# A change to a kernel

A Trainium2 kernel in Tile. Each change is traced through the code before it is run; then its result is given, and at the end why.

## The inputs

From the reference program:

~~~python
D_MODEL = 2048
BATCH = 1
SEQ = 512
DEPTH = 1
CHUNK = 64
Q_BLOCK = 128
SSM_WIDTH = 1024
SSM_GROUP = 16
SSM_GROUPS = SSM_WIDTH // SSM_GROUP
SSM_STATE = 64
ATTN_WIDTH = 1024
N_HEADS = 8
HEAD_DIM = ATTN_WIDTH // N_HEADS // 2
V_DIM = 2 * HEAD_DIM
IN_WIDTH = SSM_WIDTH + 3 * ATTN_WIDTH + 2 * D_MODEL
_FF_RAW = -(-8 * D_MODEL // 3)
D_FF = -(-_FF_RAW // 256) * 256
N_BUCKETS = 32
MAX_DISTANCE = 128
RMS_EPS = 1e-6
SUBLN_EPS = 1e-5
kernel_name = "hybrid_s5_diffattn_gated_block"
~~~

The reference program's inputs, by name, type and shape:

~~~text
x: float32 [1, 512, 2048]
norm1_w: float32 [1, 2048]
w_in: float32 [1, 2048, 8192]
lam_re: float32 [1, 64, 64]
lam_im: float32 [1, 64, 64]
log_step: float32 [1, 64]
ssm_b_re: float32 [1, 64, 64, 16]
ssm_b_im: float32 [1, 64, 64, 16]
ssm_c_re: float32 [1, 64, 16, 64]
ssm_c_im: float32 [1, 64, 16, 64]
ssm_d: float32 [1, 1024]
w_glu: float32 [1, 1024, 1024]
b_glu: float32 [1, 1024]
q_norm_w: float32 [1, 64]
k_norm_w: float32 [1, 64]
lambda_q1: float32 [1, 64]
lambda_k1: float32 [1, 64]
lambda_q2: float32 [1, 64]
lambda_k2: float32 [1, 64]
subln_w: float32 [1, 128]
w_proj_ssm: float32 [1, 1024, 2048]
w_proj_attn: float32 [1, 1024, 2048]
w_out: float32 [1, 2048, 2048]
rel_bias: float32 [32, 8]
norm2_w: float32 [1, 2048]
w_ffn_gate: float32 [1, 2048, 5632]
w_ffn_up: float32 [1, 2048, 5632]
w_ffn_down: float32 [1, 5632, 2048]
~~~

## The kernel

This version passes the check below. Parts that the changes do not touch are left out, as marked.

~~~python
import math
from contextlib import ExitStack, contextmanager
import concourse.bass as bass
import concourse.tile as tile
from concourse import mybir
from concourse.masks import make_identity
F32 = mybir.dt.float32
F32R = mybir.dt.float32r
I32 = mybir.dt.int32
AF = mybir.ActivationFunctionType
ALU = mybir.AluOpType
AX = mybir.AxisListType
PSUM = bass.MemoryType.PSUM
DRAM = bass.MemoryType.DRAM
P = 128
T = 512
D = 2048
NT = T // P
KD = D // P
SW = 1024
AW = 1024
DFF = 5632
NH = 8
NREL = 639
LAMBDA_INIT = 0.8 - 0.6 * math.exp(-0.3 * 0)
CK = 2
class Block:
    def __init__(self, ctx, tc, a):
        self.ctx, self.tc, self.nc, self.a = ctx, tc, tc.nc, a
        self.bands = [0, 10_000_000, 20_000_000]
        tc.cur_priority = self.bands[1]
        pool = lambda name, bufs, **kw: ctx.enter_context(tc.tile_pool(name=name, bufs=bufs, **kw))
        self.cst = pool("cst", 1)
        self.wp = pool("wp", 2)
        self.sl = pool("sl", 1)
        self.wk = pool("wk", 7)
        self.ps = pool("ps", 3, space=PSUM)
        self.dr = pool("dr", 1, space=DRAM)
        self.n = 0
    @contextmanager
    def band(self, i):
        old = self.tc.cur_priority
        self.tc.cur_priority = self.bands[i]
        yield
        self.bands[i] = self.tc.cur_priority
        self.tc.cur_priority = old
    def uid(self, s):
        self.n += 1
        return f"{s}_{self.n}"
    def work(self, shape=(P, T), dt=F32):
        return self.wk.tile(list(shape), dt, tag="wk", name=self.uid("wk"))
    def aux(self):
        return self.ps.tile([P, T], F32, tag="aux", bufs=3, name=self.uid("aux"))
    def slab(self, tag, shape, dt):
        return self.sl.tile(list(shape), dt, tag=tag, name=self.uid(tag))
    def constants(self):
        nc, a = self.nc, self.a
        self.ident = self.cst.tile([P, P], F32, name="ident")
        make_identity(nc, self.ident)
        self.mask = self.cst.tile([P, 4, 2, 16], F32, name="mask")
        nc.vector.memset(self.mask, 0.0)
        nc.vector.memset(self.mask[0:64, :, 0, :], 1.0)
        nc.vector.memset(self.mask[64:128, :, 1, :], 1.0)
        self.nmask = self.cst.tile([P, 4, 2, 16], F32, name="nmask")
        nc.vector.tensor_scalar(self.nmask, self.mask, -1.0, None, op0=ALU.mult)
        self.d_skip = self.cst.tile([P, SW // P], F32, name="d_skip")
        nc.sync.dma_start(self.d_skip, a["ssm_d"][0].rearrange("(t p) -> p t", p=P))
    def rsqrt(self, pool, v, n):
        nc = self.nc
        f = pool.tile([P, n], F32, tag=f"rs_f{n}", name=self.uid("rs"))
        yi = pool.tile([P, n], I32, tag=f"rs_i{n}", name=self.uid("rs"))
        t = pool.tile([P, n], F32, tag=f"rs_t{n}", name=self.uid("rs"))
        nc.vector.tensor_copy(f, v.bitcast(I32))
        nc.vector.tensor_scalar(yi, f, -0.5, 1597463007.0, op0=ALU.mult, op1=ALU.add)
        y = yi.bitcast(F32)
        for _ in range(3):
            nc.vector.tensor_tensor(t, y, y, op=ALU.mult)
            nc.vector.tensor_tensor(t, t, v, op=ALU.mult)
            nc.vector.tensor_scalar(t, t, -0.5, 1.5, op0=ALU.mult, op1=ALU.add)
            nc.vector.tensor_tensor(y, y, t, op=ALU.mult)
        return y
    def exp(self, pool, x, n):
        nc = self.nc
        new = lambda dt=F32: pool.tile([P, n], dt, name=self.uid("ex"))
# ... lines 85 to 111 left out
    def sincos(self, pool, th, n):
        nc = self.nc
        new = lambda: pool.tile([P, n], F32, name=self.uid("sc"))
        ts = nc.vector.tensor_scalar
        tt = nc.vector.tensor_tensor
        k, kh, r, q, z, sp, cp = new(), new(), new(), new(), new(), new(), new()
# ... lines 118 to 131 left out
        tt(sp, sp, z, op=ALU.mult)
        ts(sp, sp, -1.6666654611e-1, None, op0=ALU.add)
        tt(sp, sp, z, op=ALU.mult)
        tt(sp, sp, r, op=ALU.mult)
        tt(sp, sp, r, op=ALU.add)
# ... lines 137 to 143 left out
        f, f2, odd, even, sg = new(), new(), new(), new(), new()
# ... lines 145 to 151 left out
        tt(s, sp, even, op=ALU.mult)
# ... lines 153 to 155 left out
        tt(q, sp, odd, op=ALU.mult)
        tt(c, c, q, op=ALU.add)
        two = new()
        ts(two, f2, 4.0, None, op0=ALU.is_equal)
# ... lines 160 to 165 left out
    def s5_params(self):
        nc, a, tc = self.nc, self.a, self.tc
        NJ = 32
        keep = lambda name, shape=(P, NJ): self.cst.tile(list(shape), F32, name=name)
        ts, tt = nc.vector.tensor_scalar, nc.vector.tensor_tensor
        with tc.tile_pool(name="s5p", bufs=1) as pool:
            new = lambda: pool.tile([P, NJ], F32, name=self.uid("sp"))
            nat = pool.tile([NJ, 3, P], F32, name="s5nat")
            ls = pool.tile([NJ, 2], F32, name="s5ls")
            nc.sync.dma_start(nat[:, 0, :], a["lam_re"][0].rearrange("(j g) p -> j (g p)", g=2))
            nc.sync.dma_start(nat[:, 1, :], a["lam_im"][0].rearrange("(j g) p -> j (g p)", g=2))
            nc.sync.dma_start(ls, a["log_step"][0].rearrange("(j g) -> j g", g=2))
            nc.vector.tensor_copy(
                nat[:, 2, :].rearrange("j (g p) -> j g p", g=2), ls.unsqueeze(2).broadcast_to([NJ, 2, 64]))
            tp = self.aux()
            for i in range(3):
                nc.tensor.transpose(tp[:, i * NJ:(i + 1) * NJ], nat[:, i, :], self.ident[:NJ, :NJ])
            lr, li, lst = new(), new(), new()
            ts(lr, tp[:, 0:NJ], -1e-4, None, op0=ALU.min)
            nc.vector.tensor_copy(li, tp[:, NJ:2 * NJ])
            nc.vector.tensor_copy(lst, tp[:, 2 * NJ:3 * NJ])
# ... lines 187 to 215 left out
            tmp = pool.tile([P, NJ, 8], F32, name="s5tmp")
# ... lines 217 to 253 left out
    def s5_pools(self, stack):
        e = lambda name, bufs: stack.enter_context(self.tc.tile_pool(name=name, bufs=bufs))
        self.s5a = e("s5a", 1)
        self.s5w = e("s5w", 8)
        self.s5s = e("s5s", 8)
    def s5_weights(self, t):
# ... lines 260 to 262 left out
        br = pool.tile([P, 4, 16], F32, tag="br", name=self.uid("br"))
        bi = pool.tile([P, 4, 16], F32, tag="bi", name=self.uid("bi"))
        for dst, src in ((br, a["ssm_b_re"]), (bi, a["ssm_b_im"])):
# ... lines 266 to 268 left out
        bb = pool.tile([P, 2, 4, 16], F32, tag="bb", name=self.uid("bb"))
        q = pool.tile([P, 4, 16], F32, tag="bq", name=self.uid("bq"))
# ... lines 271 to 276 left out
        bh = pool.tile([P, 2, 4, 16], F32R, tag="bh", name=self.uid("bh"))
        bl = pool.tile([P, 2, 4, 16], F32, tag="bl", name=self.uid("bl"))
        nc.vector.tensor_copy(bh, bb)
        tt(bl, bb, bh.bitcast(F32), op=ALU.subtract)
        blk = pool.tile([P, 4, 2, 4, 32], F32, tag="blk", name=self.uid("blk"))
        for ri in range(2):
            for r in range(4):
                src = bh.bitcast(F32) if r % 2 == 0 else bl
                tt(blk[:, :, ri, r, :].rearrange("p q (g c) -> p q g c", g=2),
                   src[:, ri].unsqueeze(2).broadcast_to([P, 4, 2, 16]), self.mask, op=ALU.mult)
        BT = pool.tile([P, 4, 2, P], F32R, tag="BT", bufs=2, name=self.uid("BT"))
        for h in range(2):
            tp = self.aux()
            for q in range(2):
                for ri in range(2):
                    nc.tensor.transpose(tp[:, (2 * q + ri) * P:(2 * q + ri + 1) * P],
                                        blk[:, 2 * h + q, ri].rearrange("p r c -> p (r c)"), self.ident)
            nc.scalar.activation(BT[:, 2 * h:2 * h + 2].rearrange("p q r s -> p (q r s)"), tp, AF.Copy)
        cn = pool.tile([P, 2, 2, 64], F32, tag="cn", name=self.uid("cn"))
        for ri, src in enumerate((a["ssm_c_re"], a["ssm_c_im"])):
            for d in range(2):
                nc.gpsimd.dma_start(cn[:, ri, d, :], src[0, 8 * t:8 * t + 8].rearrange("g c p -> (g c) p"))
        CT = pool.tile([P, 2, P], F32, tag="CT", bufs=2, name=self.uid("CT"))
        tp = self.aux()
        for ri in range(2):
            nc.tensor.transpose(tp[:, ri * P:(ri + 1) * P], cn[:, ri].rearrange("p d s -> p (d s)"), self.ident)
            tt(CT[:, ri].rearrange("p (q g c) -> p q g c", q=4, g=2),
               tp[:, ri * P:(ri + 1) * P].rearrange("p (q g c) -> p q g c", q=4, g=2),
               self.mask if ri == 0 else self.nmask, op=ALU.mult)
        return BT, CT
    def s5_table(self, j):
        nc = self.nc
        c = self.s5w.tile([P, T], F32, tag="s5w", name=self.uid("c"))
        s = self.s5w.tile([P, T], F32, tag="s5w", name=self.uid("s"))
        nc.scalar.activation(c[:, 0:16], self.c16[:, j, :], AF.Copy)
        nc.scalar.activation(s[:, 0:16], self.s16[:, j, :], AF.Copy)
        for n, pc, ps, nps in self.pw:
            lo, hi = slice(0, n), slice(n, 2 * n)
            nc.scalar.activation(c[:, hi], c[:, lo], AF.Copy, scale=pc[:, j:j + 1])
            nc.scalar.activation(s[:, hi], s[:, lo], AF.Copy, scale=pc[:, j:j + 1])
            nc.vector.scalar_tensor_tensor(c[:, hi], s[:, lo], nps[:, j:j + 1], c[:, hi], op0=ALU.mult, op1=ALU.add)
            nc.vector.scalar_tensor_tensor(s[:, hi], c[:, lo], ps[:, j:j + 1], s[:, hi], op0=ALU.mult, op1=ALU.add)
        return c, s
    def s5_tile(self, t, u):
        nc = self.nc
        tt = nc.vector.tensor_tensor
        BT, CT = self.s5_weights(t)
        uh = self.s5w.tile([P, T], F32R, tag="s5w", name=self.uid("uh"))
        ul = self.s5w.tile([P, T], F32R, tag="s5w", name=self.uid("ul"))
        nc.scalar.activation(uh, u, AF.Copy)
        tt(ul, u, uh.bitcast(F32), op=ALU.subtract)
        ust = self.s5a.tile([P, 4, T], F32R, tag="ust", name=self.uid("ust"))
        for q in range(4):
            for r in range(4):
                nc.gpsimd.dma_start(ust[32 * r:32 * r + 32, q, :], (uh if r < 2 else ul)[32 * q:32 * q + 32, :])
        new = lambda: self.s5w.tile([P, T], F32, tag="s5w", name=self.uid("t"))
        states = []
        for q in range(4):
            j = 4 * t + q
            c, s = self.s5_table(j)
            bu = []
            for ri in range(2):
                b = self.aux()
                nc.tensor.matmul(b, BT[:, q, ri, :], ust[:, q, :], start=True, stop=True)
                bu.append(b)
            mag = self.mag[:, j:j + 1].broadcast_to([P, T])
            t1, t2 = new(), new()
            tt(t1, c, bu[0], op=ALU.mult)
# ... lines 345 to 352 left out
            sr = self.s5s.tile([P, T], F32, tag="s5s", name=self.uid("sr"))
            si = self.s5s.tile([P, T], F32, tag="s5s", name=self.uid("si"))
# ... lines 355 to 358 left out
            tt(t4, c, t3, op=ALU.mult)
            tt(si, si, t4, op=ALU.add)
            states.append((sr, si))
        y = self.aux()
        for ri in range(2):
            for q in range(4):
                nc.tensor.matmul(y[32 * q:32 * q + 32, :], CT[:, ri, 32 * q:32 * q + 32], states[q][ri],
                                 start=(ri == 0), stop=(ri == 1))
        nc.vector.scalar_tensor_tensor(u, u, self.d_skip[:, t:t + 1], y, op0=ALU.mult, op1=ALU.add)
    def wchunk(self, w, k0, c0):
        nc = self.nc
        with self.band(0):
            raw = self.wp.tile([P, CK, T], F32, tag="raw", bufs=3, name=self.uid("raw"))
            nc.sync.dma_start(raw, w[k0 * P:(k0 + CK) * P, c0:c0 + T].rearrange("(k p) c -> p k c", p=P))
            hi = self.wp.tile([P, CK, T], F32R, tag="whi", name=self.uid("whi"))
            lo = self.wp.tile([P, CK, T], F32R, tag="wlo", name=self.uid("wlo"))
            nc.scalar.activation(hi, raw, AF.Copy)
            nc.vector.tensor_tensor(lo, raw, hi.bitcast(F32), op=ALU.subtract)
        return hi, lo
    def linear(self, form, w, nk, c0, x, evac, k0=0):
        nc = self.nc
        acc = [self.ps.tile([P, T], F32, tag="lin", bufs=5, name=self.uid("lin")) for _ in range(4)]
        for kc in range(nk // CK):
            hi, lo = self.wchunk(w, k0 + kc * CK, c0)
            with self.band(2):
                for kk in range(CK):
                    k = kc * CK + kk
                    xh, xl = x(k)
                    for b in range(4):
                        bs = slice(b * P, (b + 1) * P)
                        if form == "A":
                            pairs = ((xh[:, bs], hi[:, kk, :]), (xh[:, bs], lo[:, kk, :]), (xl[:, bs], hi[:, kk, :]))
                        else:
                            pairs = ((hi[:, kk, bs], xh), (hi[:, kk, bs], xl), (lo[:, kk, bs], xh))
                        for i, (l, r) in enumerate(pairs):
                            nc.tensor.matmul(acc[b], l, r, start=(k == 0 and i == 0), stop=(k == nk - 1 and i == 2))
        for b in range(4):
            evac(b, acc[b])
    def split(self, hi, lo, x):
        self.nc.scalar.activation(hi, x, AF.Copy)
        self.nc.vector.tensor_tensor(lo, x, hi.bitcast(F32), op=ALU.subtract)
    def split_scaled(self, hi, lo, x, s):
        self.nc.scalar.activation(hi, x, AF.Copy, scale=s)
        self.nc.vector.scalar_tensor_tensor(lo, x, s, hi.bitcast(F32), op0=ALU.mult, op1=ALU.subtract)
    def column(self, name, src, n):
        t = self.cst.tile([P, n], F32, name=name)
        self.nc.sync.dma_start(t, src.rearrange("(k p) -> p k", p=P))
        return t
    def norm1(self):
        nc, a = self.nc, self.a
        x = a["x"][0].rearrange("(i p) d -> i p d", p=P)
        xs = [self.slab(tag, (P, 2, D), F32) for tag in ("s5", "s7")]
        for i in range(NT):
            nc.sync.dma_start(xs[i // 2][:, i % 2, :], x[i])
        w1 = self.column("norm1_w", a["norm1_w"][0], KD)
        self.hT = [(self.slab("s1", (P, 8, T), F32R), self.slab("s3", (P, 8, T), F32R)),
                   (self.slab("s2", (P, 8, T), F32R), self.slab("s4", (P, 8, T), F32R))]
        ss = self.cst.tile([P, NT, 4], F32, name="ss1")
        for i in range(NT):
            xi = xs[i // 2][:, i % 2, :]
            for c in range(4):
                nc.scalar.activation(self.work(), xi[:, c * T:(c + 1) * T], AF.Square, accum_out=ss[:, i, c:c + 1])
            v = self.cst.tile([P, 1], F32, name=f"v1_{i}")
            nc.vector.tensor_reduce(v, ss[:, i, :], op=ALU.add, axis=AX.X)
            nc.vector.tensor_scalar(v, v, 1.0 / D, 1e-6, op0=ALU.mult, op1=ALU.add)
            r = self.rsqrt(self.cst, v, 1)
            nc.vector.tensor_scalar(xi, xi, r, None, op0=ALU.mult)
        for k in range(KD):
            tp = self.aux()
            for i in range(NT):
                nc.tensor.transpose(tp[:, i * P:(i + 1) * P], xs[i // 2][:, i % 2, k * P:(k + 1) * P], self.ident)
            hi, lo = self.hT[k // 8]
            self.split_scaled(hi[:, k % 8, :], lo[:, k % 8, :], tp, w1[:, k:k + 1])
    def pair(self, parts):
        return lambda k: (parts[k // 8][0][:, k % 8, :], parts[k // 8][1][:, k % 8, :])
    def attn_consts(self):
        nc, a = self.nc, self.a
        c = lambda name, shape: self.cst.tile(list(shape), F32, name=name)
        self.qw, self.kw, self.sw = c("qw", (P, 1)), c("kw", (P, 1)), c("sw", (P, 1))
        for dst, src in ((self.qw, a["q_norm_w"]), (self.kw, a["k_norm_w"])):
# ... lines 439 to 441 left out
        nc.vector.tensor_scalar(self.qw, self.qw, 0.125, None, op0=ALU.mult)
        nc.vector.tensor_scalar(self.sw, self.sw, 1.0 - LAMBDA_INIT, None, op0=ALU.mult)
        self.nlam = c("nlam", (P, 1))
        self.strip = self.dr.tile([NH, P, 640], F32, name="strip")
        with self.tc.tile_pool(name="ac", bufs=1) as pool:
            lam = pool.tile([P, 4, 64], F32, name="lam4")
            for i, n in enumerate(("lambda_q1", "lambda_k1", "lambda_q2", "lambda_k2")):
                nc.gpsimd.dma_start(lam[:, i, :], a[n][0:1, :].broadcast_to([P, 64]))
            pr = pool.tile([P, 2, 64], F32, name="lampr")
            l4 = lam.rearrange("p (m q) d -> p m q d", q=2)
            nc.vector.tensor_tensor(pr, l4[:, :, 0, :], l4[:, :, 1, :], op=ALU.mult)
            sm = pool.tile([P, 2], F32, name="lamsm")
            nc.vector.tensor_reduce(sm, pr, op=ALU.add, axis=AX.X)
            e = self.exp(pool, sm, 2)
            nc.vector.tensor_tensor(self.nlam, e[:, 1:2], e[:, 0:1], op=ALU.subtract)
            nc.vector.tensor_scalar(self.nlam, self.nlam, -LAMBDA_INIT, None, op0=ALU.add)
            oh = pool.tile([32, 640], F32, name="onehot")
            rb = pool.tile([32, NH], F32, name="relb")
            nc.gpsimd.dma_start(oh, a["onehot"])
            nc.gpsimd.dma_start(rb, a["rel_bias"])
            row = pool.tile([NH, 640], F32, name="row")
            for c0 in (0, 320):
                tp = self.aux()
                nc.tensor.matmul(tp[:NH, :320], rb, oh[:, c0:c0 + 320], start=True, stop=True)
                nc.vector.tensor_copy(row[:, c0:c0 + 320], tp[:NH, :320])
            nc.gpsimd.dma_start(self.strip, row.unsqueeze(1).broadcast_to([NH, P, 640]))
    def attn_pools(self, stack):
        e = lambda name, bufs: stack.enter_context(self.tc.tile_pool(name=name, bufs=bufs))
        self.at = e("at", 2)
        self.aw = e("aw", 6)
    def awork(self, shape=(P, T)):
        return self.aw.tile(list(shape), F32, tag="aw", name=self.uid("aw"))
    def bias_tile(self, h):
        nc = self.nc
        t = self.at.tile([P, T], F32, tag="bias", bufs=4, name=self.uid("bias"))
        s = self.strip[h]
        nc.gpsimd.dma_start(t, bass.AP(tensor=s.tensor, offset=s.offset + 127, ap=[[639, P], [1, T]]))
        nc.vector.memset(t[0:64, 448:512], -1e30)
        return t
    def qk_evac(self, out, w):
        nc = self.nc
        def evac(i, ps):
            z = self.awork()
            with self.band(0):
                nc.scalar.activation(z, ps, AF.Copy)
            sq = self.awork()
            nc.scalar.activation(sq, z, AF.Square)
            v = self.at.tile([P, 8], F32, tag="v8", name=self.uid("v8"))
            nc.vector.tensor_reduce(v, sq.rearrange("p (g d) -> p g d", d=64), op=ALU.add, axis=AX.X)
            nc.vector.tensor_scalar(v, v, 1.0 / 64, 1e-6, op0=ALU.mult, op1=ALU.add)
            r = self.rsqrt(self.at, v, 8)
            nc.vector.tensor_tensor(z.rearrange("p (g d) -> p g d", d=64), z.rearrange("p (g d) -> p g d", d=64),
                                    r.unsqueeze(2).broadcast_to([P, 8, 64]), op=ALU.mult)
            tp = self.aux()
            for h in range(4):
                nc.tensor.transpose(tp[:, h * P:(h + 1) * P], z[:, h * P:(h + 1) * P], self.ident)
            nc.scalar.activation(out[:, :, i * P:(i + 1) * P], tp.rearrange("p (h t) -> p h t", h=4), AF.Copy, scale=w)
        return evac
    def attention(self, half, qT, kT, v, oT):
        nc = self.nc
        small = lambda n: self.at.tile([P, n], F32, tag=f"a{n}", bufs=4, name=self.uid("as"))
        bias = [self.bias_tile(4 * half + h) for h in range(4)]
        for i in range(NT):
            W = P * (i + 1)
            o = self.awork()
            for h in range(4):
                s, mx, z = [], small(2), small(2)
                for m in range(2):
                    ms = slice(64 * m, 64 * m + 64)
                    sp = self.aux()
                    nc.tensor.matmul(sp[:, :W], qT[ms, h, i * P:(i + 1) * P], kT[ms, h, 0:W], start=True, stop=True)
                    sb = self.awork()
                    nc.vector.tensor_tensor_reduce(sb[:, :W], sp[:, :W], bias[h][:, T - W:T], 1.0, -3.0e38,
                                                   op0=ALU.add, op1=ALU.max, accum_out=mx[:, m:m + 1])
                    s.append(sb)
                nc.vector.tensor_scalar(mx, mx, -1.0, None, op0=ALU.mult)
                for m in range(2):
                    nc.scalar.activation(s[m][:, :W], s[m][:, :W], AF.Exp, bias=mx[:, m:m + 1], accum_out=z[:, m:m + 1])
                rz = small(2)
                nc.vector.reciprocal(rz, z)
                nc.vector.tensor_tensor(rz[:, 1:2], rz[:, 1:2], self.nlam, op=ALU.mult)
                nc.vector.tensor_scalar(s[0][:, :W], s[0][:, :W], rz[:, 0:1], None, op0=ALU.mult)
                nc.vector.scalar_tensor_tensor(s[0][:, :W], s[1][:, :W], rz[:, 1:2], s[0][:, :W], op0=ALU.mult, op1=ALU.add)
                tp = self.aux()
                for kt in range(i + 1):
                    nc.tensor.transpose(tp[:, kt * P:(kt + 1) * P], s[0][:, kt * P:(kt + 1) * P], self.ident)
                pT = s[1]
                nc.scalar.activation(pT[:, :W], tp[:, :W], AF.Copy)
                op = self.aux()
                for kt in range(i + 1):
                    nc.tensor.matmul(op[:, :P], pT[:, kt * P:(kt + 1) * P],
                                     v[:, kt, (4 * half + h) * P:(4 * half + h + 1) * P], start=(kt == 0), stop=(kt == i))
                nc.scalar.activation(o[:, h * P:(h + 1) * P], op[:, :P], AF.Copy)
            sq = self.awork()
            nc.scalar.activation(sq, o, AF.Square)
            vv = small(4)
            nc.vector.tensor_reduce(vv, sq.rearrange("p (h d) -> p h d", h=4), op=ALU.add, axis=AX.X)
            nc.vector.tensor_scalar(vv, vv, 1.0 / P, 1e-5, op0=ALU.mult, op1=ALU.add)
            r = self.rsqrt(self.at, vv, 4)
            nc.vector.tensor_tensor(o.rearrange("p (h d) -> p h d", h=4), o.rearrange("p (h d) -> p h d", h=4),
                                    r.unsqueeze(2).broadcast_to([P, 4, P]), op=ALU.mult)
            tp = self.aux()
            for h in range(4):
                nc.tensor.transpose(tp[:, h * P:(h + 1) * P], o[:, h * P:(h + 1) * P], self.ident)
            nc.scalar.activation(sq, tp, AF.Copy, scale=self.sw)
            nc.gpsimd.dma_start(oT[4 * half:4 * half + 4, :, i * P:(i + 1) * P].rearrange("h e t -> e h t"),
                                sq.rearrange("p (h t) -> p h t", h=4))
    def build(self, out):
        nc, a, tc = self.nc, self.a, self.tc
# ... lines 551 to 556 left out
        w_in = a["w_in"][0]
        hx = self.pair(self.hT)
        y = self.slab("s5", (P, 8, T), F32)
        def u_evac(cg):
            def evac(b, ps):
                with self.band(0):
                    nc.scalar.activation(y[:, 4 * cg + b, :], ps, AF.Copy)
            return evac
# ... lines 565 to 571 left out
        gates = self.dr.tile([32, P, T], F32, name="gates")
        def gate_evac(cg):
            def evac(b, ps):
                g = self.work()
                with self.band(0):
                    nc.scalar.activation(g, ps, AF.Sigmoid)
                nc.gpsimd.dma_start(gates[4 * cg + b], g)
            return evac
# ... lines 580 to 582 left out
        def v_evac(cg):
            def evac(b, ps):
                with self.band(0):
                    nc.scalar.activation(v[:, b, cg * T:(cg + 1) * T], ps, AF.Copy)
            return evac
        for cg in range(2):
            self.linear("A", w_in, KD, 3072 + cg * T, hx, v_evac(cg))
        r2 = ExitStack()
        self.attn_pools(r2)
        oT = self.dr.tile([NH, P, T], F32, name="oT")
        for half in range(2):
            qT = self.at.tile([P, 4, T], F32, tag="qT", name=self.uid("qT"))
            kT = self.at.tile([P, 4, T], F32, tag="kT", name=self.uid("kT"))
            self.linear("A", w_in, KD, 1024 + half * T, hx, self.qk_evac(qT, self.qw))
            self.linear("A", w_in, KD, 2048 + half * T, hx, self.qk_evac(kT, self.kw))
            self.attention(half, qT, kT, v, oT)
        r2.close()
        yh, yl = self.slab("s1", (P, 8, T), F32R), self.slab("s3", (P, 8, T), F32R)
        for t in range(8):
            nc.scalar.activation(y[:, t, :], y[:, t, :], AF.Gelu_apprx_tanh)
        for t in range(8):
            self.split(yh[:, t, :], yl[:, t, :], y[:, t, :])
        gh, gl = self.slab("s2", (P, 8, T), F32R), self.slab("s4", (P, 8, T), F32R)
        def glu_evac(cg):
            def evac(b, ps):
                t = 4 * cg + b
                g = self.work()
                with self.band(0):
                    nc.scalar.activation(g, ps, AF.Sigmoid, bias=bglu[:, t:t + 1])
                nc.vector.tensor_tensor(g, g, y[:, t, :], op=ALU.mult)
                self.split(gh[:, t, :], gl[:, t, :], g)
            return evac
        for cg in range(2):
            self.linear("B", a["w_glu"][0], 8, cg * T, self.pair([(yh, yl)]), glu_evac(cg))
        ms = [self.slab("s1", (P, 8, T), F32), self.slab("s3", (P, 8, T), F32)]
        def gate(idx):
            g = self.work()
            nc.gpsimd.dma_start(g, gates[idx])
            return g
        def ssm_evac(cg):
            g = [gate(4 * cg + b) for b in range(4)]
            def evac(b, ps):
                t = 4 * cg + b
                with self.band(0):
                    nc.vector.tensor_tensor(ms[t // 8][:, t % 8, :], ps, g[b], op=ALU.mult)
            return evac
        for cg in range(4):
            self.linear("B", a["w_proj_ssm"][0], 8, cg * T, self.pair([(gh, gl)]), ssm_evac(cg))
        late = self.ctx.enter_context(tc.tile_pool(name="late", bufs=1))
        def lslab(tag, shape, dt):
            return late.tile(list(shape), dt, tag=tag, name=self.uid(tag))
        of = self.slab("s5", (P, NH, T), F32)
# ... lines 635 to 639 left out
        m = [(self.slab("s2", (P, 8, T), F32R), self.slab("s4", (P, 8, T), F32R)),
             (lslab("s8", (P, 8, T), F32R), lslab("s9", (P, 8, T), F32R))]
        def attn_evac(cg):
            g = [gate(16 + 4 * cg + b) for b in range(4)]
            def evac(b, ps):
                t = 4 * cg + b
                with self.band(0):
                    nc.vector.tensor_tensor(g[b], ps, g[b], op=ALU.mult)
                nc.vector.tensor_tensor(g[b], g[b], ms[t // 8][:, t % 8, :], op=ALU.add)
                self.split(m[t // 8][0][:, t % 8, :], m[t // 8][1][:, t % 8, :], g[b])
            return evac
        for cg in range(4):
            self.linear("B", a["w_proj_attn"][0], 8, cg * T, self.pair([(oh, ol)]), attn_evac(cg))
        x2 = [self.slab("s5", (P, NT, 1024), F32), self.slab("s1", (P, NT, 1024), F32)]
        xv = a["x"][0].rearrange("(i p) d -> p i d", p=P)
        for s in range(2):
            nc.sync.dma_start(x2[s], xv[:, :, s * 1024:(s + 1) * 1024])
        x2s = lambda cg, i: x2[cg // 2][:, i, (cg % 2) * T:(cg % 2 + 1) * T]
        ss = self.cst.tile([P, NT, 4], F32, name="ss2")
        h2 = [(self.slab("s7", (P, 8, T), F32R), lslab("s6", (P, 8, T), F32R)),
              (self.slab("s3", (P, 8, T), F32R), self.slab("s2", (P, 8, T), F32R))]
        def out_evac(cg):
            def evac(i, ps):
                with self.band(0):
                    nc.vector.tensor_tensor(x2s(cg, i), x2s(cg, i), ps, op=ALU.add)
                nc.scalar.activation(self.work(), x2s(cg, i), AF.Square, accum_out=ss[:, i, cg:cg + 1])
            return evac
        for cg in range(4):
            self.linear("A", a["w_out"][0], KD, cg * T, self.pair(m), out_evac(cg))
            for kk in range(4):
                k = 4 * cg + kk
                tp = self.aux()
                for i in range(NT):
                    nc.tensor.transpose(tp[:, i * P:(i + 1) * P], x2s(cg, i)[:, kk * P:(kk + 1) * P], self.ident)
                self.split_scaled(h2[k // 8][0][:, k % 8, :], h2[k // 8][1][:, k % 8, :], tp, w2[:, k:k + 1])
        v2 = self.cst.tile([P, NT], F32, name="v2")
        nc.vector.tensor_reduce(v2, ss, op=ALU.add, axis=AX.X)
        nc.vector.tensor_scalar(v2, v2, 1.0 / D, 1e-6, op0=ALU.mult, op1=ALU.add)
        r2 = self.rsqrt(self.cst, v2, NT)
        ones = self.cst.tile([P, P], F32, name="ones")
        nc.vector.memset(ones, 1.0)
        R = self.cst.tile([P, T], F32, name="R")
        tp = self.aux()
        for i in range(NT):
            dg = self.work((P, P))
            nc.vector.tensor_scalar(dg, self.ident, r2[:, i:i + 1], None, op0=ALU.mult)
            nc.tensor.matmul(tp[:, i * P:(i + 1) * P], ones, dg, start=True, stop=True)
        nc.vector.tensor_copy(R, tp)
        h2x = self.pair(h2)
        ncg = DFF // T
        ov = out[0].rearrange("(i p) d -> i p d", p=P)
        for c0 in range(0, ncg, 2):
            cgs = range(c0, min(c0 + 2, ncg))
            last = c0 + 2 >= ncg
            act = (self.slab("s4", (P, 8, T), F32R), lslab("s8", (P, 8, T), F32R))
            for cg in cgs:
                sg = [self.work() for _ in range(4)]
                def g_evac(b, ps):
                    with self.band(0):
                        nc.vector.tensor_tensor(sg[b], ps, R, op=ALU.mult)
                    nc.scalar.activation(sg[b], sg[b], AF.Silu)
                def u_evac(b, ps):
                    t = 4 * (cg - c0) + b
                    u = self.work()
                    with self.band(0):
                        nc.vector.tensor_tensor(u, ps, R, op=ALU.mult)
                    nc.vector.tensor_tensor(u, u, sg[b], op=ALU.mult)
                    self.split(act[0][:, t, :], act[1][:, t, :], u)
                self.linear("B", a["w_ffn_gate"][0], KD, cg * T, h2x, g_evac)
                self.linear("B", a["w_ffn_up"][0], KD, cg * T, h2x, u_evac)
            for oc in range(4):
                def d_evac(i, ps):
                    with self.band(0):
                        nc.vector.tensor_tensor(x2s(oc, i), x2s(oc, i), ps, op=ALU.add)
                    if last:
                        nc.sync.dma_start(ov[i, :, oc * T:(oc + 1) * T], x2s(oc, i))
                self.linear("A", a["w_ffn_down"][0], 4 * len(cgs), oc * T, self.pair([act]), d_evac, k0=4 * c0)
_INS = ["x", "norm1_w", "w_in", "lam_re", "lam_im", "log_step", "ssm_b_re", "ssm_b_im", "ssm_c_re", "ssm_c_im",
# ... lines 718 to 720 left out
def _onehot(np):
    starts = [0, 1, 2, 3, 4, 5, 6, 7, 8, 12, 16, 23, 32, 46, 64, 91]
    m = np.zeros((32, 640), np.float32)
    for r in range(NREL):
        rel = r - 511
        b = max(i for i, s in enumerate(starts) if s <= abs(rel))
        m[b + (16 if rel > 0 else 0), r] = 1.0
    return m
def kernel(**inputs):
# ... lines 730 to 734 left out
    for name in _INS + ["onehot"]:
        arr = _onehot(_np) if name == "onehot" else _np.ascontiguousarray(inputs[name])
        arrays[f"in_{name}_dram"] = arr
        aps[name] = nc.dram_tensor(f"in_{name}_dram", arr.shape, mybir.dt.from_np(arr.dtype), kind="ExternalInput").ap()
    out = nc.dram_tensor("out_0_dram", (1, T, D), F32, kind="ExternalOutput").ap()
    with tile.TileContext(nc) as tc:
        with ExitStack() as ctx:
            Block(ctx, tc, aps).build(out)
    r = _run(nc, [arrays], core_ids=[0])
    return r.results[0]["out_0_dram"]
~~~

## The check

Each version is built for the chip and then run in the instruction-level simulator with its race detector on. The run must end, and the outputs must be finite and agree with the reference within bounds. A version can fail by a data race, a semaphore race, a deadlock, NaN or inf, wrong values, a read of memory that it has not written, or a refusal by the build. The simulator fills memory that was never written with NaN and refuses most reads of bytes that still belong to an earlier tile. Tile gives a tile its slot at its first write; tiles of one tag take their slots in the order in which the code first writes them, while other ready work may be reordered; a deadlock over slots is found when the kernel is built. The race detector takes semaphore waits and drains, with what follows from them, as order. Queue order serves between TensorE's matmuls and transposes, except in the row-tile case below; on another engine it does not order a compute instruction's write after an earlier compute instruction's read, whatever the distance. It also counts as data races, when nothing orders them, two engines on one PSUM bank and 32-partition quadrant, reads included; two matmuls from different row tiles of one tiling mode into one bank and quadrant; and two Pool instructions in which different Q7 cores both read or both write the same 16 partitions, the cores being counted from each operand's start partition. A wait on an engine's compute instruction covers its earlier compute instructions. Most reads of SBUF or PSUM bytes last written under another tensor's name are refused, padding included.

## Change 1, to the kernel above

~~~diff
--- before.py
+++ after.py
@@ -33,8 +33,8 @@
         self.cst = pool("cst", 1)
         self.wp = pool("wp", 2)
         self.sl = pool("sl", 1)
-        self.wk = pool("wk", 7)
-        self.ps = pool("ps", 3, space=PSUM)
+        self.wk = pool("wk", 5)
+        self.ps = pool("ps", 1, space=PSUM)
         self.dr = pool("dr", 1, space=DRAM)
         self.n = 0
     @contextmanager
@@ -49,8 +49,10 @@
         return f"{s}_{self.n}"
     def work(self, shape=(P, T), dt=F32):
         return self.wk.tile(list(shape), dt, tag="wk", name=self.uid("wk"))
-    def aux(self):
-        return self.ps.tile([P, T], F32, tag="aux", bufs=3, name=self.uid("aux"))
+    def bank(self, tag):
+        return self.ps.tile([P, T], F32, tag=tag, bufs={"lin": 4, "S": 2}.get(tag, 1), name=self.uid(tag))
+    def any_bank(self, k):
+        return self.bank("SSTO"[k % 4])
     def slab(self, tag, shape, dt):
         return self.sl.tile(list(shape), dt, tag=tag, name=self.uid(tag))
     def constants(self):
@@ -64,7 +66,7 @@
         self.nmask = self.cst.tile([P, 4, 2, 16], F32, name="nmask")
         nc.vector.tensor_scalar(self.nmask, self.mask, -1.0, None, op0=ALU.mult)
         self.d_skip = self.cst.tile([P, SW // P], F32, name="d_skip")
-        nc.sync.dma_start(self.d_skip, a["ssm_d"][0].rearrange("(t p) -> p t", p=P))
+        nc.gpsimd.dma_start(self.d_skip, a["ssm_d"][0].rearrange("(t p) -> p t", p=P))
     def rsqrt(self, pool, v, n):
         nc = self.nc
         f = pool.tile([P, n], F32, tag=f"rs_f{n}", name=self.uid("rs"))
@@ -172,12 +174,12 @@
             new = lambda: pool.tile([P, NJ], F32, name=self.uid("sp"))
             nat = pool.tile([NJ, 3, P], F32, name="s5nat")
             ls = pool.tile([NJ, 2], F32, name="s5ls")
-            nc.sync.dma_start(nat[:, 0, :], a["lam_re"][0].rearrange("(j g) p -> j (g p)", g=2))
-            nc.sync.dma_start(nat[:, 1, :], a["lam_im"][0].rearrange("(j g) p -> j (g p)", g=2))
-            nc.sync.dma_start(ls, a["log_step"][0].rearrange("(j g) -> j g", g=2))
+            nc.gpsimd.dma_start(nat[:, 0, :], a["lam_re"][0].rearrange("(j g) p -> j (g p)", g=2))
+            nc.gpsimd.dma_start(nat[:, 1, :], a["lam_im"][0].rearrange("(j g) p -> j (g p)", g=2))
+            nc.gpsimd.dma_start(ls, a["log_step"][0].rearrange("(j g) -> j g", g=2))
             nc.vector.tensor_copy(
                 nat[:, 2, :].rearrange("j (g p) -> j g p", g=2), ls.unsqueeze(2).broadcast_to([NJ, 2, 64]))
-            tp = self.aux()
+            tp = self.bank("T")
             for i in range(3):
                 nc.tensor.transpose(tp[:, i * NJ:(i + 1) * NJ], nat[:, i, :], self.ident[:NJ, :NJ])
             lr, li, lst = new(), new(), new()
@@ -286,7 +288,7 @@
                    src[:, ri].unsqueeze(2).broadcast_to([P, 4, 2, 16]), self.mask, op=ALU.mult)
         BT = pool.tile([P, 4, 2, P], F32R, tag="BT", bufs=2, name=self.uid("BT"))
         for h in range(2):
-            tp = self.aux()
+            tp = self.bank("T")
             for q in range(2):
                 for ri in range(2):
                     nc.tensor.transpose(tp[:, (2 * q + ri) * P:(2 * q + ri + 1) * P],
@@ -297,7 +299,7 @@
             for d in range(2):
                 nc.gpsimd.dma_start(cn[:, ri, d, :], src[0, 8 * t:8 * t + 8].rearrange("g c p -> (g c) p"))
         CT = pool.tile([P, 2, P], F32, tag="CT", bufs=2, name=self.uid("CT"))
-        tp = self.aux()
+        tp = self.bank("T")
         for ri in range(2):
             nc.tensor.transpose(tp[:, ri * P:(ri + 1) * P], cn[:, ri].rearrange("p d s -> p (d s)"), self.ident)
             tt(CT[:, ri].rearrange("p (q g c) -> p q g c", q=4, g=2),
@@ -336,7 +338,7 @@
             c, s = self.s5_table(j)
             bu = []
             for ri in range(2):
-                b = self.aux()
+                b = self.bank("S")
                 nc.tensor.matmul(b, BT[:, q, ri, :], ust[:, q, :], start=True, stop=True)
                 bu.append(b)
             mag = self.mag[:, j:j + 1].broadcast_to([P, T])
@@ -359,7 +361,7 @@
             tt(t4, c, t3, op=ALU.mult)
             tt(si, si, t4, op=ALU.add)
             states.append((sr, si))
-        y = self.aux()
+        y = self.bank("O")
         for ri in range(2):
             for q in range(4):
                 nc.tensor.matmul(y[32 * q:32 * q + 32, :], CT[:, ri, 32 * q:32 * q + 32], states[q][ri],
@@ -377,7 +379,7 @@
         return hi, lo
     def linear(self, form, w, nk, c0, x, evac, k0=0):
         nc = self.nc
-        acc = [self.ps.tile([P, T], F32, tag="lin", bufs=5, name=self.uid("lin")) for _ in range(4)]
+        acc = [self.bank("lin") for _ in range(4)]
         for kc in range(nk // CK):
             hi, lo = self.wchunk(w, k0 + kc * CK, c0)
             with self.band(2):
@@ -402,14 +404,15 @@
         self.nc.vector.scalar_tensor_tensor(lo, x, s, hi.bitcast(F32), op0=ALU.mult, op1=ALU.subtract)
     def column(self, name, src, n):
         t = self.cst.tile([P, n], F32, name=name)
-        self.nc.sync.dma_start(t, src.rearrange("(k p) -> p k", p=P))
+        self.nc.gpsimd.dma_start(t, src.rearrange("(k p) -> p k", p=P))
         return t
     def norm1(self):
         nc, a = self.nc, self.a
         x = a["x"][0].rearrange("(i p) d -> i p d", p=P)
         xs = [self.slab(tag, (P, 2, D), F32) for tag in ("s5", "s7")]
-        for i in range(NT):
-            nc.sync.dma_start(xs[i // 2][:, i % 2, :], x[i])
+        with self.band(0):
+            for i in range(NT):
+                nc.sync.dma_start(xs[i // 2][:, i % 2, :], x[i])
         w1 = self.column("norm1_w", a["norm1_w"][0], KD)
         self.hT = [(self.slab("s1", (P, 8, T), F32R), self.slab("s3", (P, 8, T), F32R)),
                    (self.slab("s2", (P, 8, T), F32R), self.slab("s4", (P, 8, T), F32R))]
@@ -424,7 +427,7 @@
             r = self.rsqrt(self.cst, v, 1)
             nc.vector.tensor_scalar(xi, xi, r, None, op0=ALU.mult)
         for k in range(KD):
-            tp = self.aux()
+            tp = self.any_bank(k)
             for i in range(NT):
                 nc.tensor.transpose(tp[:, i * P:(i + 1) * P], xs[i // 2][:, i % 2, k * P:(k + 1) * P], self.ident)
             hi, lo = self.hT[k // 8]
@@ -461,10 +464,12 @@
             nc.gpsimd.dma_start(rb, a["rel_bias"])
             row = pool.tile([NH, 640], F32, name="row")
             for c0 in (0, 320):
-                tp = self.aux()
+                tp = self.bank("O")
                 nc.tensor.matmul(tp[:NH, :320], rb, oh[:, c0:c0 + 320], start=True, stop=True)
                 nc.vector.tensor_copy(row[:, c0:c0 + 320], tp[:NH, :320])
-            nc.gpsimd.dma_start(self.strip, row.unsqueeze(1).broadcast_to([NH, P, 640]))
+            one = self.dr.tile([NH, 640], F32, name="strip_row")
+            nc.gpsimd.dma_start(one, row)
+            nc.gpsimd.dma_start(self.strip, one.unsqueeze(1).broadcast_to([NH, P, 640]))
     def attn_pools(self, stack):
         e = lambda name, bufs: stack.enter_context(self.tc.tile_pool(name=name, bufs=bufs))
         self.at = e("at", 2)
@@ -478,61 +483,65 @@
         nc.gpsimd.dma_start(t, bass.AP(tensor=s.tensor, offset=s.offset + 127, ap=[[639, P], [1, T]]))
         nc.vector.memset(t[0:64, 448:512], -1e30)
         return t
-    def qk_evac(self, out, w):
-        nc = self.nc
-        def evac(i, ps):
-            z = self.awork()
-            with self.band(0):
-                nc.scalar.activation(z, ps, AF.Copy)
+    def qk_prep(self, src, w):
+        nc = self.nc
+        out = self.at.tile([P, 4, T], F32, tag="qk", bufs=4, name=self.uid("qk"))
+        v = self.at.tile([P, NT * 8], F32, tag="v8", name=self.uid("v8"))
+        grp = lambda t: t.rearrange("p (g d) -> p g d", d=64)
+        zs = []
+        for i in range(NT):
+            z = self.at.tile([P, T], F32, tag="z", bufs=4, name=self.uid("z"))
+            nc.gpsimd.dma_start(z, src[:, i, :])
             sq = self.awork()
             nc.scalar.activation(sq, z, AF.Square)
-            v = self.at.tile([P, 8], F32, tag="v8", name=self.uid("v8"))
-            nc.vector.tensor_reduce(v, sq.rearrange("p (g d) -> p g d", d=64), op=ALU.add, axis=AX.X)
-            nc.vector.tensor_scalar(v, v, 1.0 / 64, 1e-6, op0=ALU.mult, op1=ALU.add)
-            r = self.rsqrt(self.at, v, 8)
-            nc.vector.tensor_tensor(z.rearrange("p (g d) -> p g d", d=64), z.rearrange("p (g d) -> p g d", d=64),
-                                    r.unsqueeze(2).broadcast_to([P, 8, 64]), op=ALU.mult)
-            tp = self.aux()
+            nc.vector.tensor_reduce(v[:, 8 * i:8 * i + 8], grp(sq), op=ALU.add, axis=AX.X)
+            zs.append(z)
+        nc.vector.tensor_scalar(v, v, 1.0 / 64, 1e-6, op0=ALU.mult, op1=ALU.add)
+        r = self.rsqrt(self.at, v, NT * 8)
+        for i, z in enumerate(zs):
+            nc.vector.tensor_tensor(grp(z), grp(z), r[:, 8 * i:8 * i + 8].unsqueeze(2).broadcast_to([P, 8, 64]), op=ALU.mult)
+            tp = self.bank("T")
             for h in range(4):
                 nc.tensor.transpose(tp[:, h * P:(h + 1) * P], z[:, h * P:(h + 1) * P], self.ident)
             nc.scalar.activation(out[:, :, i * P:(i + 1) * P], tp.rearrange("p (h t) -> p h t", h=4), AF.Copy, scale=w)
-        return evac
-    def attention(self, half, qT, kT, v, oT):
-        nc = self.nc
-        small = lambda n: self.at.tile([P, n], F32, tag=f"a{n}", bufs=4, name=self.uid("as"))
+        return out
+    def attention(self, half, qk, v, oT):
+        nc = self.nc
+        small = lambda n: self.at.tile([P, n], F32, tag=f"a{n}", bufs=8, name=self.uid("as"))
         bias = [self.bias_tile(4 * half + h) for h in range(4)]
+        qT, kT = self.qk_prep(qk[half], self.qw), self.qk_prep(qk[2 + half], self.kw)
         for i in range(NT):
             W = P * (i + 1)
-            o = self.awork()
+            op = self.bank("O")
             for h in range(4):
                 s, mx, z = [], small(2), small(2)
+                sp = [self.bank("S")[:, :W] for _ in range(2)]
                 for m in range(2):
                     ms = slice(64 * m, 64 * m + 64)
-                    sp = self.aux()
-                    nc.tensor.matmul(sp[:, :W], qT[ms, h, i * P:(i + 1) * P], kT[ms, h, 0:W], start=True, stop=True)
-                    sb = self.awork()
-                    nc.vector.tensor_tensor_reduce(sb[:, :W], sp[:, :W], bias[h][:, T - W:T], 1.0, -3.0e38,
+                    nc.tensor.matmul(sp[m], qT[ms, h, i * P:(i + 1) * P], kT[ms, h, 0:W], start=True, stop=True)
+                for m in range(2):
+                    sb = self.awork()[:, :W]
+                    nc.vector.tensor_tensor_reduce(sb, sp[m], bias[h][:, T - W:T], 1.0, -3.0e38,
                                                    op0=ALU.add, op1=ALU.max, accum_out=mx[:, m:m + 1])
                     s.append(sb)
                 nc.vector.tensor_scalar(mx, mx, -1.0, None, op0=ALU.mult)
                 for m in range(2):
-                    nc.scalar.activation(s[m][:, :W], s[m][:, :W], AF.Exp, bias=mx[:, m:m + 1], accum_out=z[:, m:m + 1])
+                    nc.scalar.activation(s[m], s[m], AF.Exp, bias=mx[:, m:m + 1], accum_out=z[:, m:m + 1])
                 rz = small(2)
                 nc.vector.reciprocal(rz, z)
                 nc.vector.tensor_tensor(rz[:, 1:2], rz[:, 1:2], self.nlam, op=ALU.mult)
-                nc.vector.tensor_scalar(s[0][:, :W], s[0][:, :W], rz[:, 0:1], None, op0=ALU.mult)
-                nc.vector.scalar_tensor_tensor(s[0][:, :W], s[1][:, :W], rz[:, 1:2], s[0][:, :W], op0=ALU.mult, op1=ALU.add)
-                tp = self.aux()
+                nc.vector.tensor_scalar(s[0], s[0], rz[:, 0:1], None, op0=ALU.mult)
+                nc.vector.scalar_tensor_tensor(s[0], s[1], rz[:, 1:2], s[0], op0=ALU.mult, op1=ALU.add)
+                tp = self.bank("T")
                 for kt in range(i + 1):
                     nc.tensor.transpose(tp[:, kt * P:(kt + 1) * P], s[0][:, kt * P:(kt + 1) * P], self.ident)
                 pT = s[1]
-                nc.scalar.activation(pT[:, :W], tp[:, :W], AF.Copy)
-                op = self.aux()
+                nc.scalar.activation(pT, tp[:, :W], AF.Copy)
                 for kt in range(i + 1):
-                    nc.tensor.matmul(op[:, :P], pT[:, kt * P:(kt + 1) * P],
+                    nc.tensor.matmul(op[:, h * P:(h + 1) * P], pT[:, kt * P:(kt + 1) * P],
                                      v[:, kt, (4 * half + h) * P:(4 * half + h + 1) * P], start=(kt == 0), stop=(kt == i))
-                nc.scalar.activation(o[:, h * P:(h + 1) * P], op[:, :P], AF.Copy)
-            sq = self.awork()
+            o, sq = self.awork(), self.awork()
+            nc.scalar.activation(o, op, AF.Copy)
             nc.scalar.activation(sq, o, AF.Square)
             vv = small(4)
             nc.vector.tensor_reduce(vv, sq.rearrange("p (h d) -> p h d", h=4), op=ALU.add, axis=AX.X)
@@ -540,7 +549,7 @@
             r = self.rsqrt(self.at, vv, 4)
             nc.vector.tensor_tensor(o.rearrange("p (h d) -> p h d", h=4), o.rearrange("p (h d) -> p h d", h=4),
                                     r.unsqueeze(2).broadcast_to([P, 4, P]), op=ALU.mult)
-            tp = self.aux()
+            tp = self.bank("T")
             for h in range(4):
                 nc.tensor.transpose(tp[:, h * P:(h + 1) * P], o[:, h * P:(h + 1) * P], self.ident)
             nc.scalar.activation(sq, tp, AF.Copy, scale=self.sw)
@@ -587,21 +596,28 @@
             return evac
         for cg in range(2):
             self.linear("A", w_in, KD, 3072 + cg * T, hx, v_evac(cg))
+        qk = self.dr.tile([4, P, NT, T], F32, name="qk")
+        def qk_evac(idx):
+            def evac(i, ps):
+                z = self.work()
+                with self.band(0):
+                    nc.scalar.activation(z, ps, AF.Copy)
+                nc.gpsimd.dma_start(qk[idx, :, i, :], z)
+            return evac
+        for idx in (0, 2, 1, 3):
+            self.linear("A", w_in, KD, 1024 + idx * T, hx, qk_evac(idx))
+        for t in range(8):
+            nc.scalar.activation(y[:, t, :], y[:, t, :], AF.Gelu_apprx_tanh)
         r2 = ExitStack()
         self.attn_pools(r2)
         oT = self.dr.tile([NH, P, T], F32, name="oT")
         for half in range(2):
-            qT = self.at.tile([P, 4, T], F32, tag="qT", name=self.uid("qT"))
-            kT = self.at.tile([P, 4, T], F32, tag="kT", name=self.uid("kT"))
-            self.linear("A", w_in, KD, 1024 + half * T, hx, self.qk_evac(qT, self.qw))
-            self.linear("A", w_in, KD, 2048 + half * T, hx, self.qk_evac(kT, self.kw))
-            self.attention(half, qT, kT, v, oT)
+            self.attention(half, qk, v, oT)
         r2.close()
         yh, yl = self.slab("s1", (P, 8, T), F32R), self.slab("s3", (P, 8, T), F32R)
         for t in range(8):
-            nc.scalar.activation(y[:, t, :], y[:, t, :], AF.Gelu_apprx_tanh)
-        for t in range(8):
-            self.split(yh[:, t, :], yl[:, t, :], y[:, t, :])
+            with self.band(0):
+                self.split(yh[:, t, :], yl[:, t, :], y[:, t, :])
         gh, gl = self.slab("s2", (P, 8, T), F32R), self.slab("s4", (P, 8, T), F32R)
         def glu_evac(cg):
             def evac(b, ps):
@@ -609,8 +625,8 @@
                 g = self.work()
                 with self.band(0):
                     nc.scalar.activation(g, ps, AF.Sigmoid, bias=bglu[:, t:t + 1])
-                nc.vector.tensor_tensor(g, g, y[:, t, :], op=ALU.mult)
-                self.split(gh[:, t, :], gl[:, t, :], g)
+                    nc.vector.tensor_tensor(g, g, y[:, t, :], op=ALU.mult)
+                    self.split(gh[:, t, :], gl[:, t, :], g)
             return evac
         for cg in range(2):
             self.linear("B", a["w_glu"][0], 8, cg * T, self.pair([(yh, yl)]), glu_evac(cg))
@@ -645,8 +661,8 @@
                 t = 4 * cg + b
                 with self.band(0):
                     nc.vector.tensor_tensor(g[b], ps, g[b], op=ALU.mult)
-                nc.vector.tensor_tensor(g[b], g[b], ms[t // 8][:, t % 8, :], op=ALU.add)
-                self.split(m[t // 8][0][:, t % 8, :], m[t // 8][1][:, t % 8, :], g[b])
+                    nc.vector.tensor_tensor(g[b], g[b], ms[t // 8][:, t % 8, :], op=ALU.add)
+                    self.split(m[t // 8][0][:, t % 8, :], m[t // 8][1][:, t % 8, :], g[b])
             return evac
         for cg in range(4):
             self.linear("B", a["w_proj_attn"][0], 8, cg * T, self.pair([(oh, ol)]), attn_evac(cg))
@@ -668,7 +684,7 @@
             self.linear("A", a["w_out"][0], KD, cg * T, self.pair(m), out_evac(cg))
             for kk in range(4):
                 k = 4 * cg + kk
-                tp = self.aux()
+                tp = self.any_bank(k)
                 for i in range(NT):
                     nc.tensor.transpose(tp[:, i * P:(i + 1) * P], x2s(cg, i)[:, kk * P:(kk + 1) * P], self.ident)
                 self.split_scaled(h2[k // 8][0][:, k % 8, :], h2[k // 8][1][:, k % 8, :], tp, w2[:, k:k + 1])
@@ -679,7 +695,7 @@
         ones = self.cst.tile([P, P], F32, name="ones")
         nc.vector.memset(ones, 1.0)
         R = self.cst.tile([P, T], F32, name="R")
-        tp = self.aux()
+        tp = self.bank("O")
         for i in range(NT):
             dg = self.work((P, P))
             nc.vector.tensor_scalar(dg, self.ident, r2[:, i:i + 1], None, op0=ALU.mult)
@@ -693,7 +709,8 @@
             last = c0 + 2 >= ncg
             act = (self.slab("s4", (P, 8, T), F32R), lslab("s8", (P, 8, T), F32R))
             for cg in cgs:
-                sg = [self.work() for _ in range(4)]
+                sg4 = lslab("s9", (P, 4, T), F32)
+                sg = [sg4[:, b, :] for b in range(4)]
                 def g_evac(b, ps):
                     with self.band(0):
                         nc.vector.tensor_tensor(sg[b], ps, R, op=ALU.mult)
@@ -737,7 +754,7 @@
         arrays[f"in_{name}_dram"] = arr
         aps[name] = nc.dram_tensor(f"in_{name}_dram", arr.shape, mybir.dt.from_np(arr.dtype), kind="ExternalInput").ap()
     out = nc.dram_tensor("out_0_dram", (1, T, D), F32, kind="ExternalOutput").ap()
-    with tile.TileContext(nc) as tc:
+    with tile.TileContext(nc, schedule_with_timeline_sim=True) as tc:
         with ExitStack() as ctx:
             Block(ctx, tc, aps).build(out)
     r = _run(nc, [arrays], core_ids=[0])
~~~

### Trace

1. The hunks, in order.
- Pools: `wk` 7 to 5 slots; `ps` default 1.
- `aux` replaced by `bank`: tags lin 4, S 2, T 1, O 1; `any_bank` cycles S,S,T,O.
- `d_skip`, `nat`, `ls`, `column` loads move from sync to gpsimd.
- `s5_params`, `s5_weights`: `tp` on T. `s5_tile`: `b` on S, `y` on O.
- `linear`: `acc` on lin, 4 slots (was 5).
- `norm1`: x loads in band 0; `tp` on `any_bank`.
- `attn_consts`: `tp` on O; `row` goes through DRAM tile `one` to `strip`.
- `qk_evac` replaced by `qk_prep`: tags qk (4), z (4), v8 [P,32], rsqrt n=32.
- `attention`: `small` bufs 8; `op` one O bank for four heads; `sp` two S banks; `o` taken after the head loop.
- `build`: DRAM tile `qk`; four linears before attention; Gelu moved earlier; evac tails moved to band 0.
- `w_out` loop on `any_bank`; `R` on O; `sg` on late tag s9.
- `schedule_with_timeline_sim=True`.

2. PSUM total. 4+2+1+1 = 8 tiles of [128,512] fp32, 2 KiB each: 8 banks, the same as 3+5 before. It fits.

3. Is any PSUM tag over-held? lin: four `acc` live at once in four slots; the next `linear` waits on the four evacs, which need no lin slot. S in `s5_tile`: `bu[0]`, `bu[1]` take both slots; trip q+1 needs them released by readers written earlier in trip q. Lines 345 to 352 and 355 to 358 are left out. T in `s5_weights`: h=0 is read by the `BT` copy before h=1 writes; the `CT` tile follows. `norm1`: k=0,1 on S, 2 on T, 3 on O, k=15 on O; each is read by `split_scaled` only. In `attention`, O is held by `op` over h=0..3, and the head loop takes only S and T. T of head h is freed by `activation(pT, tp[:, :W], AF.Copy)`; S by the two `tensor_tensor_reduce`. No holder waits on its own tag.

4. Four accumulation groups in bank O. The Trainium skill (PSUM — Partial Sum Buffer) states that a first matmul clears the written-bits of the whole bank on its quadrants, keeps the data, and that two groups open together break. Here `for kt in range(i + 1)` runs inside one h. i=0: four single matmuls, columns 0:128 up to 384:512. i=2: h=0 does kt 0,1,2, then h=1 starts with `start=(kt == 0)`; columns 0:128 lose their bits but receive no more matmuls. i=3 likewise with four. Can head h+1 start before head h ends? All write tile `op` in code order, and `op`'s first matmul of h+1 needs `pT` through the single T slot, which is released only by head h's copy. That does not by itself force order on the remaining kt matmuls of h; those are ready once that same copy ends, while h+1 still needs transposes and a copy. Tile's tracking of same-bank writers keeps TensorE order. `activation(o, op, AF.Copy)` reads 512 columns, all four blocks written.

5. Row tiles. `qT[ms, ...]` with m=0 starts at partition 0, m=1 at 64: two row tiles, now back to back. `sp = [self.bank("S")[:, :W] for _ in range(2)]` gives two live tiles, so two banks. Slot reuse by the next head follows the VectorE read of that slot, which waits on the earlier matmul.

6. `wk` with 5 slots. `ssm_evac(cg)` and `attn_evac(cg)` hold four gate tiles until the evac; the fifth slot takes the first gate of cg+1, the others wait on evac of cg, written earlier. Those waits sit on the gpsimd queue, and the linear's weights load on sync, so cg finishes. The FFN previously held four `sg` plus `u`; now `sg` is `sg4` and only `u` uses `wk`. `qk_evac`, `gate_evac`, `glu_evac` hold one tile each.

7. Tag s9. The first holder is `m[1][1]`, [P,8,512] = 16 KiB, last read by the `w_out` linears. `sg4` is 8 KiB, so the slot does not grow. It is first written by `g_evac` after `R`, which follows all `w_out` work. Per cg: `g_evac` writes b=0..3, `u_evac` reads them; `sg4` of cg+1 waits on `u_evac` of cg, whose linear precedes it. `h2` uses s7, s6, s3, s2 and `act` uses s4, s8, so s9 has no other live holder.

8. `qk_prep`. Columns: idx 0,1 give 1024, 1536 (q halves); idx 2,3 give 2048, 2560 (k halves); `qk[half]` and `qk[2 + half]` match the old offsets. `qk[idx, :, i, :]` is written for i=0..3 and read as `src[:, i, :]`, same name, 2 KiB rows. Four `z` stay live until `r`: `bufs=4` suffices; the k call waits on the q call's transposes. `v` columns 0:8 to 24:32 are all written before `tensor_scalar(v, v, ...)`. Tag qk: two live per half, four slots. `aw` (6): two `sb` per head, then `o`, `sq`. `bias` holds four of four; half 1 waits on half 0. On the gpsimd queue the `oT` stores of half 0 are written ahead of those loads.

9. SBUF in the attention phase, per partition. `wk` drops 14 to 10 KiB (−4). `at`: qT, kT were 2×8×2 = 32 KiB, qk is 4×8 = 32 KiB; z adds 4×2 = 8 KiB; v8 and three rs tags grow from 32 B to 128 B × 2 slots, +768 B; `small` adds about 256 B. Net about +5 KiB. Printed parts: `sl` s1–s5, s7 96 KiB, `wp` 12+8+8 = 28, `wk` 10, `at` about 49.5, `aw` 12: 195.5 KiB against about 208. `cst` and the slab of `v` lie partly in omitted lines, so the total cannot be formed. The late phase: 96+28+10+48 = 182 KiB, 4 KiB below before.

10. Moved DMAs. `d_skip` [128,8] and `column` [128,16] are element-strided; the Trainium skill (DMA: Bandwidth & Descriptors) says such a pattern costs one descriptor per element: 1024 and 2048, or 64 and 128 per engine, 16 B each. No cast, no transpose, no PSUM operand. `one` receives all 8×640 of `row`, written in both 320 halves; the broadcast repeats only the source, which that page allows, and Tile orders the second DMA on `one`.

11. Gelu on `y` in place now precedes attention; it follows the S5 updates written earlier, and attention does not read `y`. `yh`, `yl` take s1, s3 after the last `hx` reader, now the idx=3 linear. Band moves alter priority, not dependencies.

12. Weighing. No printed line gives a certain fault. The riskiest new access is the shared O bank, closed by the `kt` loop finishing inside each h; next the back-to-back row-tile matmuls, closed by the two S tiles. Open risks: about 5 KiB more SBUF during attention, and a slot cycle under tighter tags with the new scheduling option, on which the Trainium skill does not say anything. The forecast is a pass.

Verdict before the run: it passes the check (chance of passing: 66 in 100).

### Result

The version passed the check.

## Why change 1 passed

A near version failed with a data race:

~~~text
PsumBankConflict: PSUM bank conflict (core 0): PE WRITE(S_1131_7217) and the earlier PE WRITE(S_1131_7217) both use PSUM bank 0, partitions 0-31, and nothing orders them: the earlier instruction is PE instruction #3136 and engine PE is only synchronized with PE instructions through #3125. PSUM collision: two Tensor Engine matmuls from different row tiles (stationary operands at SBUF partitions 0 and 64, tiling mode 64x128) write the same PSUM bank quadrant (partitions 0-127 and 0-127) without ordering. The PE array runs different row tiles of one tiling mode concurrently; on trn2 this is NRT error 1004 (PSUM_COLLISION) at 4 or more fp32 columns per matmul and silently wrong sums at 1-2 colum [cut]
~~~

From that version to this one:

~~~diff
--- before.py
+++ after.py
@@ -516,9 +516,5 @@
             for h in range(4):
                 s, mx, z = [], small(2), small(2)
-                if W <= 256:
-                    b = self.bank("S")
-                    sp = [b[:, 0:W], b[:, 256:256 + W]]
-                else:
-                    sp = [self.bank("S")[:, :W] for _ in range(2)]
+                sp = [self.bank("S")[:, :W] for _ in range(2)]
                 for m in range(2):
                     ms = slice(64 * m, 64 * m + 64)
~~~

The place most likely to break was the pair of score matmuls in `attention`, which the change put back to back. `qT[ms, h, ...]` starts at partition 0 for m=0 and at partition 64 for m=1, so they come from different row tiles.

The Trainium skill (PSUM — Partial Sum Buffer) states that two such TensorE writes into one bank and quadrant collide, and the message says the same. The line `sp = [self.bank("S")[:, :W] for _ in range(2)]` takes two live tiles, so each row tile has its own bank. The kernel before the change had the same protection, with one `sp = self.aux()` per m.

The near version, for `W <= 256` (i=0 and i=1), took one tile `b` and used `b[:, 0:W]` and `b[:, 256:256 + W]`. The columns are disjoint but lie in one bank. The message names one tile, `S_1131_7217`, for both writes, with stationary operands at partitions 0 and 64 and tiling mode 64x128. That matches m=0 and m=1. Nothing ordered instruction #3136, since the engine was synchronized only through #3125.

The message gives error 1004 at 4 or more fp32 columns per matmul, and these write 128 or 256. On the chip, neither version was run.

The trace in hindsight. The forecast was right. Step 5 decided it: two row tiles, two live S tiles, two banks. The near version's race confirms that risk was real.

One count in step 10, "1024 and 2048, or 64 and 128 per engine, 16 B each", covers one side of each transfer. The pipeline described for gpsimd DMAs writes descriptors in pairs, one read and one write, so at a pair per element both sides together would come to 2048 and 4096.

Steps 3 and 9 rested on left-out lines, as did step 11's "follows the S5 updates written earlier". Step 4 leaned on Tile keeping same-bank TensorE order.

The result settles, for build and simulator only, the SBUF growth of about 5 KiB, the slot-cycle doubt and the shared O bank.

To carry over. When matmuls of one tiling mode whose stationary operands start at different partition offsets (here 0 and 64) are placed back to back or packed into PSUM, check that no two of them write one bank and quadrant unless something, such as a wait or an explicit drain, orders them. Disjoint columns of one bank do not separate them.
